# A change to a kernel

A Trainium2 kernel in raw Bass. Each change is traced through the code before it is run; then its result is given, and at the end why.

## The inputs

From the reference program:

~~~python
D_MODEL = 1024
BATCH = 1
SEQ = 256
DEPTH = 2
HEAD_DIM = 64
POOL_WIDTH = D_MODEL // 4
POOL_WINDOWS = (2, 4, 8, 16)
N_POOL_GROUPS = len(POOL_WINDOWS)
POOL_GROUP_DIM = POOL_WIDTH // N_POOL_GROUPS
CONV_WIDTH = (3 * D_MODEL) // 8
CONV_KERNEL = 31
SGU_WIDTH = D_MODEL - POOL_WIDTH - CONV_WIDTH
SGU_HEADS = SGU_WIDTH // HEAD_DIM
CHUNK = 128
D_MIX = POOL_WIDTH + CONV_WIDTH + SGU_WIDTH
D_IN = POOL_WIDTH + 2 * CONV_WIDTH + 2 * SGU_WIDTH
D_FF = ((8 * D_MODEL // 3 + 127) // 128) * 128
N_EXPERTS = 8
TOP_K = 2
D_FF_EXPERT = 7 * D_MODEL // 2
N_MOD = 6
EPS = 1e-6
CTX_LEN = 256
GRID_W = 64
HG_WIDTH = D_MODEL // 2
HG_DIM = 128
HG_HEADS = HG_WIDTH // HG_DIM
CHUNK_2 = 64
DA_WIDTH = D_MODEL // 4
DA_HEADS = 4
DA_V = DA_WIDTH // DA_HEADS
DA_QK = DA_V // 2
DA_QK_WIDTH = DA_HEADS * 2 * DA_QK
Q_BLOCK = 128
ROPE_THETA = 10000.0
ROPE_AXIS_DIM = DA_QK // 2
FT_WIDTH = D_MODEL // 4
FT_GROUPS = 4
MIX_WIDTH = HG_WIDTH + DA_WIDTH + FT_WIDTH
def setup_inputs(seed=0):
    out = dict(first_inputs(seed))
    for name, value in second_inputs(seed + 1).items():
        if name != "x":
            out[name + "_2"] = value
    return out
def setup_inputs(seed=0):
    import zlib
    import numpy as np
    out = dict(_drawn_inputs(seed))
    spreads = {}
    factors = {'conv_b': 5.903,
     'conv_ln_b': 4.011,
     'router_b': 4.011,
     'norm_g_2': 3.037,
     'hg_lb_logits_2': 8.0,
     'hg_onorm_2': 8.0,
     'da_subln_2': 8.0}
    for name, (base, spread) in spreads.items():
        noise = np.random.default_rng([zlib.crc32(name.encode()), seed]).standard_normal(out[name].shape)
        drawn = base * np.exp(spread * noise) if base else spread * noise
        out[name] = __import__('jax').numpy.asarray(drawn.astype(out[name].dtype))
    for name, factor in factors.items():
        out[name] = (out[name] * factor).astype(out[name].dtype)
    return out
~~~

## The kernel

This version passes the check below. Parts that the changes do not touch are left out, as marked.

~~~python
import math
from contextlib import ExitStack
import numpy as np
import concourse.bass as bass
from concourse import mybir
ALU = mybir.AluOpType
ACT = mybir.ActivationFunctionType
F32 = mybir.dt.float32
U8 = mybir.dt.uint8
I32 = mybir.dt.int32
AX_X = mybir.AxisListType.X
P = 128
D = 1024
# ... lines 14 to 18 left out
TAPS = 31
PAD = TAPS // 2
SGU_HEADS = 6
# ... lines 22 to 26 left out
E_ = 8
# ... lines 28 to 30 left out
HG = 512
HEADS = 4
# ... lines 33 to 36 left out
ATT_SCALE = 32 ** -0.5
# ... lines 38 to 41 left out
    def up(self, sem, by=1):
        s = id(sem)
        if self.it is None:
            self.n[s] = self.n.get(s, 0) + by
            return self.n[s]
        assert s in self.per, sem
        self.k[s] = self.k.get(s, 0) + by
        return self.it * self.per[s] + (self.n.get(s, 0) + self.k[s])
    def at(self, sem):
        s = id(sem)
        now = self.n.get(s, 0) + self.k.get(s, 0)
        return now if self.it is None else self.it * self.per[s] + now
# ... lines 54 to 66 left out
def on_vector(M, n):
    return M in (1, 3) or (M == 2 and n < 4)
def conds_of(M):
    return (0,) if M < 2 else (1, 2)
# ... lines 71 to 78 stand in the diff
    return 1 if T == 4 else 2
GROUP = 32
GROUPS = 3
CAP = GROUP * GROUPS
# ... lines 83 to 91 left out
def shape_constants():
# ... lines 93 to 106 left out
    for g, w in enumerate(POOL_WINDOWS):
# ... lines 108 to 136 left out
def program(nc, a, out, stages):
    ctx = ExitStack()
    with ctx:
# ... lines 140 to 166 left out
        st = sb("stats", [P, 64])
        eps = sb("eps", [P, 1])
# ... lines 169 to 242 left out
        g_tok = view(14336, 4, HG)
# ... lines 244 to 252 left out
        o_square = part(xn_flat, 1024, 2, HG)
# ... lines 254 to 265 left out
        onorm, subln = row_par[:, 0:P], row_par[:, P:P + 64]
        lam4 = row_par[:, 192:320]
        psum = ctx.enter_context(nc.psum_tensor("banks", [P, 8, 512], F32))
# ... lines 269 to 292 left out
        dve_link = sem("dve_link")
# ... lines 294 to 342 left out
        root_ready = sem("root_ready")
# ... lines 344 to 397 left out
        in_copied = sem("in_copied")
# ... lines 399 to 411 left out
        out_normed = sem("out_normed")
        out_turned = sem("out_turned")
        out_copied = sem("out_copied")
# ... lines 415 to 425 left out
        o_added = [sem(f"o_added{d}") for d in range(2)]
        SCAN = [(2, 3), (3, 2), (0, 1), (1, 0)]
        LAST = 3
# ... lines 429 to 435 stand in the diff
            return f_ch[:, t, FIRST[t], :]
        def o_bank(d):
            return psum[:, d, :]
# ... lines 439 to 448 left out
        def fourier_step(L, n):
            return (n % 2, n // 2) if n < 2 * T_OUT[L] else None
        def start_x(L):
            return sum(2 * T_OUT[m] for m in stages if m < L) + (TX if L >= 2 else 0)
# ... lines 453 to 471 left out
        T_OUT = [2, 2, 4, 2]
# ... lines 473 to 655 left out
        def banks(lo, n=1):
# ... lines 657 to 660 left out
        def _(pe):
# ... lines 662 to 670 left out
            def transpose(dst, src, n=P):
                return pe.transpose(dst, src, ident[0:n, 0:n])
# ... lines 673 to 718 left out
            def warm(n, bank):
                for _ in range(n):
                    pe.matmul(psum[:, bank, :], ones[:, :], ones[:, :].rearrange("p (o n) -> p o n", o=1).to_broadcast((P, 4, P)),
                              start=True, stop=True)
# ... lines 723 to 731 left out
            def turn_tile(t, bank, src=None):
                pe.wait_ge(xn_ready, c.up(xn_ready))
                for k in range(KC):
                    tr = transpose(psum[:, bank + k // 4, (k % 4) * P:(k % 4 + 1) * P],
                                   (xn[:, t % 2, :] if src is None else src)[:, k * P:(k + 1) * P])
                    if k < KC - 1:
                        tag(tr)
                tr.then_inc(xn_turned, 1)
# ... lines 740 to 752 left out
            def project(L, j, w, tiles, place, sem):
# ... lines 754 to 761 left out
            def mixer1(L):
# ... lines 763 to 774 left out
                for h in range(SGU_HEADS):
                    tr = transpose(psum[:, 2 + h // 4, (h % 4) * P:(h % 4 + 1) * P], sgu_raw[:, L * SGU_HEADS + h, :])
                    if h == 0:
                        tag(tr)
                tr.then_inc(sgu_turned, 1)
# ... lines 780 to 819 left out
            def out_proj1(L, w_out):
# ... lines 821 to 831 left out
                for n, (j, at) in enumerate(w_out):
# ... lines 833 to 854 left out
                owed.append(freed_of(L)[w[0]])
                warm(3, 7)
                turn_tile(0, 4)
# ... lines 858 to 878 stand in the diff
                W = T_OUT[L]
                units = [(t, h) for t in range(W) for h in range(HEADS)]
                tiles = [0]
                def tile_bank():
                    n = tiles[0]
                    tiles[0] += 1
                    if n >= 2:
                        pe.wait_ge(in_copied, c.up(in_copied))
# ... lines 887 to 897 left out
                def turn_weights(u):
                    t, h = units[u]
                    pe.wait_ge(attn_w, c.up(attn_w))
                    for kt in range(4 if t < TX else 2):
                        tr = transpose(psum[:, 6, kt * P:(kt + 1) * P], weights[:, u % 2, kt * P:(kt + 1) * P])
                    tr.then_inc(attn_wT, 1)
                def values(u):
# ... lines 905 to 909 left out
                    for n, kt in enumerate(kts):
# ... lines 911 to 956 left out
                for ch in range(4):
                    for t in range(4):
                        tr = transpose(psum[:, 2 + ch, t * P:(t + 1) * P], dqk[:, t, ch * P:(ch + 1) * P])
                tr.then_inc(dqk_turned, 1)
# ... lines 961 to 994 left out
                pe.wait_ge(in_copied, c.up(in_copied, 2))
                pay(0)
                within = W - gates_before(W)
                def gate_part(n, lv):
# ... lines 999 to 1001 left out
                    first = 2 * (len(of) * n + of.index(lv))
                    for at in (first, first + 1):
                        i, k = divmod(at, KC)
                        if k == 0 and i >= 2:
                            pe.wait_ge(in_copied, c.up(in_copied))
# ... lines 1007 to 1041 left out
                def turn_keys(n, d, decayed):
# ... lines 1043 to 1045 left out
                    for h in range(HEADS):
                        tr = transpose(turn_bank(d)[:, h * P:(h + 1) * P], k_dec[:, n % 2, d, h * P:(h + 1) * P])
                    tr.then_inc(kd_turned[d], 1)
                def new_state(n, d):
                    t = SCAN[n][d]
                    pe.wait_ge(kd_ready[d], c.up(kd_ready[d]))
                    for h in range(HEADS):
# ... lines 1053 to 1055 left out
                def outputs(n, d):
# ... lines 1057 to 1062 left out
                    if n and SCAN[n - 1][d] < W:
                        pe.wait_ge(o_added[d], c.up(o_added[d]))
                    for h in range(HEADS):
                        at = slice(h * P, (h + 1) * P)
# ... lines 1067 to 1071 left out
                warm(W, 2)
                for t in range(W):
                    pe.wait_ge(out_normed, c.up(out_normed))
                    if t >= 2:
                        pe.wait_ge(out_copied, c.up(out_copied))
                    for j in range(2):
                        tr = transpose(psum[:, 6 + t % 2, j * P:(j + 1) * P], od_tok[:, t, j * P:(j + 1) * P])
                    tr.then_inc(out_turned, 1)
                for n, step in enumerate(SCAN):
                    decayed = [c.up(sem) if n else 0 for sem in level_qk]
                    for lv in reversed(range(LEVELS)):
# ... lines 1083 to 1095 left out
                        if n == 0 and lv == 2:
                            pe.wait_ge(out_copied, c.up(out_copied, 2))
                        gate_part(n, lv)
                for d in range(2):
                    outputs(LAST, d)
# ... lines 1101 to 1118 stand in the diff
                ffT, _ = ff_space(T)
                with_gu, with_down = mods_of_ffn(L)
                waiting = []
                def ride(loads):
# ... lines 1123 to 1136 left out
                def turn_waiting():
                    while waiting:
                        mods_turn(*waiting.pop(0), 7)
                _, hb_tok = cover_space(T)
# ... lines 1141 to 1147 stand in the diff
                                       start=(k == 0), stop=(k == KC - 1))
# ... lines 1149 to 1157 stand in the diff
                first_u = 2 * len(js)
                for b in range(len(js), 11):
                    j = take(L)
                    for cc in range(2):
# ... lines 1162 to 1167 left out
                        for half, dst in enumerate(ff_banks(u, T)):
# ... lines 1169 to 1177 left out
                        if n == 0:
                            pe.wait_ge(hb_done, hidden + 4)
                            for at, (first, t) in enumerate(cover_tiles(T)):
                                for h in range(2):
                                    lo = (2 * first + h) * T * P + t * P
                                    tr = transpose(psum[:, 4 + lo // 512, lo % 512:lo % 512 + P],
                                                   hb_tok[:, at, h * P:(h + 1) * P])
                            tr.then_inc(cover_turned, 1)
# ... lines 1186 to 1198 left out
                gated = T_OUT[L]
                for s, (n, kb) in enumerate(DOWN):
# ... lines 1201 to 1204 left out
                    for t in range(T):
# ... lines 1206 to 1209 left out
                        bank = down_bank(T, n, t)
# ... lines 1211 to 1259 left out
            def turn_pick():
                pe.wait_ge(chosen, c.up(chosen))
                for ab in range(2):
                    for t in range(TX):
                        tr = transpose(psum[:, 7, (2 * ab + t) * P:(2 * ab + t + 1) * P], pick_w[:, t, ab * P:(ab + 1) * P])
                tr.then_inc(pick_turned, 1)
# ... lines 1266 to 1371 left out
            for n, (height, lo) in enumerate(PACKS):
                tr = transpose(psum[:, 6, lo:lo + height], packs[0:height, n, :], height)
            for n in range(2 * CC):
                tr = transpose(psum[:, 7, n * TAPS:(n + 1) * TAPS], conv_raw[0:TAPS, n * P:(n + 1) * P], TAPS)
            tr.then_inc(packs_turned, 1)
# ... lines 1377 to 1413 left out
        YS, YR = 8, 16
# ... lines 1415 to 1420 left out
        def _(act):
            c = Count()
            def link(ins, sem=None):
                sem = sem or act_link
                ins.then_inc(sem, 1)
                act.wait_ge(sem, c.up(sem))
            def copy_rows(bank):
                act.wait_ge(rows_ready, c.up(rows_ready))
                act.activation(rows[:, :], psum[:, bank, :], ACT.Copy).then_inc(rows_copied, 1)
# ... lines 1430 to 1434 left out
            def copy_gate_rows():
                act.wait_ge(gate_spread, c.up(gate_spread))
                for n in range(2):
                    r = slice(64 * n, 64 * n + 64)
                    ins = act.activation(gate_rows[r, :], psum[r, 2 + n, :], ACT.Copy)
                ins.then_inc(gate_ready, 1)
            def square(src, junk, at, done=ss_ready):
                act.activation(junk, src, ACT.Square, accum_out=st[:, at:at + 1]).then_inc(done, 1)
                act.wait_ge(done, c.up(done))
            def deviation(t, junk):
                square(x[:, t, :], junk, SS + t)
                act.activation(st[:, RS + t:RS + t + 1], st[:, SS + t:SS + t + 1], ACT.Sqrt, bias=eps[:, :], scale=1.0 / D)\
                    .then_inc(root_ready, 1)
# ... lines 1448 to 1450 left out
            def y_square(done, t, n, bank):
                act.wait_ge(done, c.up(done))
                square(psum[:, bank, :], junk_of[2][:, 0:512], YS + 2 * t + n, y_squared)
                first = st[:, YS + 2 * t:YS + 2 * t + 1]
                if n == 0:
                    act.activation(first, first, ACT.Identity, bias=eps[:, :], scale=1.0 / D)
                else:
                    act.activation(st[:, YR + t:YR + t + 1], st[:, YS + 2 * t + 1:YS + 2 * t + 2], ACT.Sqrt, bias=first,
                                   scale=1.0 / D).then_inc(root_ready, 1)
            def norm_copy(L, i, t, bank):
                act.wait_ge(xn_turned, c.up(xn_turned))
                s = t // TX if L >= 2 else 0
                for k in range(KC // 2, KC):
                    ins = act.activation(hT[:, k, t * P:(t + 1) * P], psum[:, bank + 1, (k - 4) * P:(k - 3) * P],
# ... lines 1465 to 1475 stand in the diff
                        c.up(w_out_done, 2)
                        if t:
                            norm_copy(L, 1, t - 1, 4)
                        x_root(t, junk_of[L])
            def mixer1(L):
# ... lines 1481 to 1486 left out
                act.activation(st[:, VR:VR + TX], st[:, AGG + 1:AGG + 2 * TX:2], ACT.Sqrt, bias=eps[:, :])\
                    .then_inc(root_ready, 1)
# ... lines 1489 to 1504 left out
                for j in range(2):
                    ins = act.activation(mixT[:, j, 0:SEQ], psum[:, j, 0:SEQ], ACT.Copy,
                                         scale=cols[:, 96 + 2 * L + j:97 + 2 * L + j])
# ... lines 1508 to 1511 left out
                act.activation(lnw[:, 1, :], psum[:, 7, 0:SEQ], ACT.Sqrt, bias=eps[:, :], scale=1.0 / CONV_W)\
                    .then_inc(root_ready, 1)
# ... lines 1514 to 1516 left out
                for ch in range(CC):
                    g, b = 96 + 10 + 3 * L + ch, 96 + 16 + 3 * L + ch
                    ins = act.activation(mixT[:, 2 + ch, 0:SEQ], conv_y[:, ch, :], ACT.Silu,
                                         bias=cols[:, b:b + 1], scale=cols[:, g:g + 1])
# ... lines 1521 to 1523 left out
            def mixer2(L):
                W = T_OUT[L]
                units = W * HEADS
                def copied(dst, f):
                    act.wait_ge(proj, c.up(proj))
                    act.activation(dst, psum[:, tiles[0] % 2, 0:dst.shape[1]], f).then_inc(in_copied, 1)
                    c.up(in_copied)
                    tiles[0] += 1
                def attention(u):
                    if u < units:
# ... lines 1534 to 1536 left out
                        N = 512 if u // HEADS < TX else SEQ
                        for m in range(2):
                            ins = act.activation(probs[:, m, 0:N], psum[:, 2 + 2 * (u % 2) + m, 0:N], ACT.Exp,
                                                 bias=st[:, NMX[u % 2] + m:NMX[u % 2] + m + 1], scale=ATT_SCALE,
                                                 accum_out=st[:, DEN[u % 2] + m:DEN[u % 2] + m + 1])
                        ins.then_inc(attn_exp, 1)
                    if 0 <= u - 2 < units:
                        act.wait_ge(attn_wT, c.up(attn_wT))
                        n = 4 if (u - 2) // HEADS < TX else 2
                        act.activation(wT[:, (u - 2) % 2, 0:n, :].rearrange("p k q -> p (k q)"),
                                       psum[:, 6, 0:n * P], ACT.Copy).then_inc(attn_wT_sb, 1)
                    if 3 <= u < units + 3 and (u - 3) % HEADS == HEADS - 1:
                        act.wait_ge(attn_o, c.up(attn_o, HEADS))
                        act.activation(od_tok[:, (u - 3) // HEADS, :], psum[:, 7, 0:256], ACT.Copy).then_inc(attn_o_sb, 1)
                tiles = [0]
                for n, (b, t) in enumerate(FIRST_TILES[L]):
                    if n in TURNED_IN[L]:
                        norm_copy(L, 0, TURNED_IN[L][n], 6 if L == 3 else 4)
# ... lines 1555 to 1560 left out
                act.activation(st[:, LAM:LAM + 2], st[:, LAM:LAM + 2], ACT.Exp).then_inc(lam_exp, 1)
                for d in range(2):
                    for h in range(HEADS):
                        n = 4 * d + h
                        act.wait_ge(proj, c.up(proj))
                        act.activation(f_ch[:, :, d, h * P:(h + 1) * P],
                                       psum[:, tiles[0] % 2, :].rearrange("p (t n) -> p t n", t=4), ACT.Sigmoid)\
                            .then_inc(in_copied, 1)
                        c.up(in_copied)
                        tiles[0] += 1
# ... lines 1571 to 1577 left out
                for h in range(HEADS):
                    copied(qT_of[L][:, h, :], ACT.Silu)
                    attention(12 + h)
                attention(16)
                attention(17)
                for t in range(gates_before(W)):
# ... lines 1584 to 1595 stand in the diff
                            .then_inc(out_copied, 1)
                heads_root(64)
                heads = lambda ap: ap.rearrange("p (h n) -> p h n", h=HEADS)
                def keys(n):
                    for d, t in enumerate(SCAN[n]):
                        act.activation(k_dec[:, n % 2, d, :], f_ch[:, t, d, :], ACT.Identity, bias=ones[:, 0:1], scale=-1.0)\
# ... lines 1602 to 1604 left out
                act.wait_ge(in_copied, c.at(in_copied))
                keys(0)
                keys(1)
                heads_out(2, 4, 6)
                for n, step in enumerate(SCAN):
# ... lines 1610 to 1615 left out
                    for d in range(2):
                        if step[d] < W:
                            act.wait_ge(level_put[d], c.up(level_put[d], LEVELS - STRIP_LEVEL))
                            for b in range(4):
                                r = slice(STRIP * b, STRIP * (b + 1))
                                ins = act.activation(heads(scores[r, n % 2, d, :])[:, :, r], near_scores[r, n % 2, d, :]
                                                     .rearrange("p (h n) -> p h n", h=HEADS), ACT.Copy)
# ... lines 1623 to 1626 left out
                    for lv in (1, 0):
                        for d in range(2):
                            if step[d] < W:
# ... lines 1630 to 1633 left out
                                for b in range(1 << lv):
                                    key, query = 2 * m * b + m * d, 2 * m * b + m * (1 - d)
                                    ins = act.activation(
                                        heads(scores[key:key + m, n % 2, d, :])[:, :, query:query + m],
                                        level_bank(d, lv)[key:key + m, 0:HEADS * m].rearrange("p (h n) -> p h n", h=HEADS),
                                        ACT.Copy)
                                ins.then_inc(far_scores[d], 1)
                    for i in range(gates_within(n - 1, W), gates_within(n, W)):
# ... lines 1642 to 1651 stand in the diff
                sg_tok, _ = cover_space(T)
                def copy_groups(i):
                    for M, n in mods_of_step(L, i - 1) if i else ():
                        if on_vector(M, n) and n % 4 == 3:
                            copy_rows(sum_bank(L, i))
                    for M, n in mods_of_step(L, i):
                        if not on_vector(M, n) and n % 4 == 3:
# ... lines 1659 to 1665 stand in the diff
                for b in range(11):
                    if (L, b) == (2, 7):
                        act.wait_ge(bounds_exp_in, 1)
                        logits_of = cols[:, 118:134]
# ... lines 1670 to 1682 left out
                if L == 0:
# ... lines 1684 to 1687 left out
                    for t in range(TX):
                        norm_copy(1, 0, t, (2, 4)[t])
                else:
# ... lines 1691 to 1694 left out
                    for t in range(T):
                        y_square(down_done, t, 1, down_bank(T, 1, t))
                        if L == 2:
                            if t >= 2:
                                norm_copy(3, 0, t - 2, 6)
                            x_root(t, junk_of[2])
            def moe(batch):
                def upper_half():
                    act.wait_ge(gathered, c.up(gathered, 2))
                    for k in range(KC // 2, KC):
                        ins = act.activation(ex_hT[:, k, :], psum[:, 4 + k // 2, (k % 2) * 2 * CAP:(k % 2 + 1) * 2 * CAP],
                                             ACT.Identity, bias=shift_col(1, 1, k, 0), scale=acol[:, 1, 1, 0, k:k + 1])
                    ins.then_inc(ex_act, 2)
                upper_half()
                def expert(half, last=False):
# ... lines 1710 to 1713 left out
                    if half and not last:
# ... lines 1715 to 1767 left out
        def _(dve):
# ... lines 1769 to 1772 left out
            def link(ins, sem=None):
                sem = sem or dve_link
                ins.then_inc(sem, 1)
                dve.wait_ge(sem, c.up(sem))
            def mods_to_columns(M, groups, bank):
                for g in groups:
                    lo = turned_at(M, g)
                    at = lambda ap: ap.rearrange("p (b q) s -> p q b s", q=4)
                    bias = cols[:, 134 + 48 * M + 16 * g:134 + 48 * M + 16 * (g + 1)].rearrange("p (n o) -> p n o", o=1)
# ... lines 1782 to 1841 left out
            def inverse(at):
                dve.wait_ge(root_ready, c.up(root_ready))
                link(dve.reciprocal(st[:, at:at + 1], st[:, at:at + 1]))
            def norm(t, dst=None):
                inverse(RS + t)
                TS(xn[:, t % 2, :] if dst is None else dst, x[:, t, :], st[:, RS + t:RS + t + 1], None, ALU.mult)\
                    .then_inc(xn_ready, 1)
            def norm_copy(L, i, t, bank):
                dve.wait_ge(xn_turned, c.up(xn_turned))
                s = t // TX if L >= 2 else 0
                for k in range(KC // 2):
                    ins = TS(hT[:, k, t * P:(t + 1) * P], psum[:, bank, k * P:(k + 1) * P],
                             acol[:, L % 2, i, s, k:k + 1], shift_col(L, i, k, s), ALU.mult, ALU.add)
                ins.then_inc(hT_dve, 1)
            def gated_add(done, t, n, bank):
                dve.wait_ge(done, c.up(done))
                at = slice(n * 512, (n + 1) * 512)
                link(TT(prod, psum[:, bank, :], gate_bc[:, 0, at], ALU.mult))
# ... lines 1860 to 1865 left out
            def gate_half(done, t, n, bank):
                dve.wait_ge(y_squared, c.up(y_squared))
                at = slice(n * 512, (n + 1) * 512)
                ins = TT(ybuf[:, t, at], psum[:, bank, :], gate_bc[:, t // TX, at], ALU.mult)
# ... lines 1870 to 1873 left out
            def normed_add(t):
                inverse(YR + t)
                STT(x[:, t, :], ybuf[:, t, :], st[:, YR + t:YR + t + 1], x[:, t, :], ALU.mult, ALU.add).then_inc(x_ready, 1)
# ... lines 1877 to 1887 stand in the diff
                    norm(t)
            def mixer1(L):
                dve.wait_ge(proj, c.up(proj, 2))
# ... lines 1891 to 1910 left out
                for t in range(TX):
                    dve.wait_ge(proj, c.up(proj))
                    link(dve.bn_stats(st[:, BN:BN + 6], psum[:, 4 + t, 0:SGU_W]))
                    dve.bn_aggr(st[:, AGG + 2 * t:AGG + 2 * t + 2], st[:, BN:BN + 6]).then_inc(var_ready, 1)
# ... lines 1915 to 1917 left out
                dve.wait_ge(root_ready, c.up(root_ready))
                link(dve.reciprocal(st[:, VR:VR + TX], st[:, VR:VR + TX]))
                if L == 0:
                    dve.wait_ge(late_in, LATE)
                for t in range(TX):
                    v = psum[:, 4 + t, 0:SGU_W]
                    link(TS(v_n[:, t, :], v, st[:, AGG + 2 * t:AGG + 2 * t + 1], st[:, VR + t:VR + t + 1],
# ... lines 1925 to 1935 left out
                for t in range(TX):
                    at = slice(t * P, (t + 1) * P)
# ... lines 1938 to 1952 left out
                dve.wait_ge(root_ready, c.up(root_ready))
# ... lines 1954 to 1960 left out
            def mixer2(L):
                W = T_OUT[L]
                X = lambda ap: ap.rearrange("p (o n) -> p o n", o=1)
                copied = c.at(in_copied)
                c.up(in_copied, len(FIRST_TILES[L]))
                for t in range(TX):
                    dve.wait_ge(in_copied, copied + FIRST_TILES[L].index((0, t)) + 1)
# ... lines 1968 to 1984 left out
                tmp = rope_tmp[:, 0, 0:64].rearrange("p (a d) -> p a d", a=2)
                link(TT(tmp, pairs[:, :, 0, :], pairs[:, :, 1, :], ALU.mult))
                dve.reduce_sum(st[:, LAM:LAM + 2], tmp, AX_X).then_inc(lam_in, 1)
                link(TS(subln, subln, 1.0 - LAM_INIT[L - 2], None, ALU.mult))
                dve.wait_ge(lam_exp, c.up(lam_exp))
                link(TT(st[:, LAM + 2:LAM + 3], st[:, LAM + 1:LAM + 2], st[:, LAM:LAM + 1], ALU.subtract))
                link(TS(st[:, LAM + 2:LAM + 3], st[:, LAM + 2:LAM + 3], -LAM_INIT[L - 2], None, ALU.add))
# ... lines 1992 to 1995 left out
                def attention_max(u):
                    N = 512 if u // HEADS < TX else SEQ
                    dve.wait_ge(attn_scores, c.up(attn_scores))
                    lo, mx, nmx = 2 + 2 * (u % 2), MX[u % 2], NMX[u % 2]
                    link(dve.reduce_max(st[:, mx:mx + 2], psum[:, lo:lo + 2, 0:N], AX_X))
                    TS(st[:, nmx:nmx + 2], st[:, mx:mx + 2], -ATT_SCALE, None, ALU.mult).then_inc(attn_max, 1)
                def attention_weights(u):
                    N = 512 if u // HEADS < TX else SEQ
                    dve.wait_ge(attn_exp, c.up(attn_exp))
                    r, d = RDEN[u % 2], DEN[u % 2]
                    link(dve.reciprocal(st[:, r:r + 2], st[:, d:d + 2]))
                    link(TT(st[:, r + 1:r + 2], st[:, r + 1:r + 2], st[:, LAM + 2:LAM + 3], ALU.mult))
                    if u >= 2:
                        dve.wait_ge(attn_wT, c.up(attn_wT))
                    link(TS(weights[:, u % 2, 0:N], probs[:, 0, 0:N], st[:, r:r + 1], None, ALU.mult))
# ... lines 2011 to 2020 stand in the diff
                def attention_squares(t):
                    dve.wait_ge(attn_o_sb, c.up(attn_o_sb))
                    head_squares(t, od_tok[:, t, :], od_square)
                units = W * HEADS
                for n in range(16):
# ... lines 2026 to 2028 left out
                    if n < 8:
                        if L == 3:
                            dve.wait_ge(in_copied, c.at(in_copied) + 1)
                            forget(n // 4, n % 4)
                        c.up(in_copied)
                        if fourier_step(L, n):
                            c.up(in_copied)
                    if n < units:
                        attention_weights(n)
# ... lines 2038 to 2047 stand in the diff
                        ins = TT(o, o, X(gain).to_broadcast((P, HEADS, width)), ALU.mult)
                        if times is not None:
                            link(ins)
                            ins = TT(tok(t), tok(t), times[:, t, :], ALU.mult)
                        ins.then_inc(out_normed, 1)
                c.up(attn_wT, 2)
                attention_squares(W - 1)
                head_norm(lambda t: od_tok[:, t, :], 64, subln, None)
                dve.wait_ge(in_copied, c.at(in_copied))
                if L == 3:
                    dve.wait_ge(forget_ready, c.up(forget_ready, 8))
                c.up(in_copied, W)
                qT = qT_of[L]
                heads = lambda ap: ap.rearrange("p (h n) -> p h n", h=HEADS)
                near = lambda ap: ap.rearrange("p (h n) -> p h n", h=HEADS)
# ... lines 2063 to 2067 left out
                def start_pair(n):
                    for d, t in enumerate(SCAN[n]):
# ... lines 2070 to 2073 left out
                def whole(n, d):
                    lo = HG - 8 + 4 * (n % 2)
                    return block_prod[:, d, lo:lo + HEADS]
                def level(n, d, lv):
# ... lines 2078 to 2100 left out
                    if want and lv >= STRIP_LEVEL:
                        s = near(near_scores[:, n % 2, d, :])
                        ps = level_bank(d, lv)
                        if lv == LEVELS - 1:
                            diag = eye[:, :].rearrange("p (o n) -> p o n", o=1).to_broadcast((P, HEADS, STRIP))
# ... lines 2106 to 2110 left out
                        mask = X(masks[:, d, lv - STRIP_LEVEL, :]).to_broadcast((P, HEADS, STRIP))
# ... lines 2112 to 2118 left out
                def update_state(n, d):
                    dve.wait_ge(state_ps[d], c.up(state_ps[d]))
                    for h in range(HEADS):
# ... lines 2122 to 2127 left out
                def add_outputs(n, d):
                    t = SCAN[n][d]
                    dve.wait_ge(scan_o[d], c.up(scan_o[d]))
                    if n in (0, 2):
                        ins = dve.tensor_copy(o_tile(t), o_bank(d))
                    else:
                        ins = TT(o_tile(t), o_tile(t), o_bank(d), ALU.add)
                    ins.then_inc(o_added[d], 1)
                for n, step in enumerate(SCAN):
# ... lines 2137 to 2142 left out
                                if SCAN[n - 1][d] < W:
                                    add_outputs(n - 1, d)
                                update_state(n - 1, d)
                for d in range(2):
# ... lines 2147 to 2162 stand in the diff
            def ffn(L, T):
                ffT, sg = ff_space(T)
# ... lines 2165 to 2171 stand in the diff
                    lo, hi = bounds[:, :, 0, :], bounds[:, :, 1, :]
                    if step == 0:
                        link(TT(bound_tmp, lo, hi, ALU.max))
                        TT(lo, lo, bound_tmp, ALU.subtract)
                        TT(hi, hi, bound_tmp, ALU.subtract).then_inc(bounds_exp_in, 1)
                    else:
                        dve.wait_ge(bounds_exp, 1)
                        link(TT(bound_tmp, lo, hi, ALU.add))
                        link(dve.reciprocal(bound_tmp, bound_tmp))
# ... lines 2181 to 2186 left out
                vector_mods(cover_loads(T) - 1, slice(0, 1))
                for u in range(2 * cover_loads(T), FFC):
# ... lines 2189 to 2192 left out
                    if u % 2 == 0:
                        vector_mods(u // 2 - 1, slice(1, None))
                    elif u < FFC - 1:
                        vector_mods(u // 2, slice(0, 1))
                for i in range(10, 11 + len(DOWN)):
                    vector_mods(i, slice(None))
# ... lines 2199 to 2209 left out
                for t in range(T):
# ... lines 2211 to 2213 left out
                    if L == 2 and t >= 2:
                        norm_copy(3, 0, t - 2, 6)
                    if L < 3:
                        norm(t)
                if L == 0:
                    for t in range(T):
                        norm_copy(1, 0, t, (2, 4)[t])
            def route():
# ... lines 2222 to 2231 left out
                bias = router_bias[:, :].rearrange("p (o e) -> p o e", o=1).to_broadcast((P, TX, E_))
# ... lines 2233 to 2366 left out
            for L in stages:
# ... lines 2368 to 2373 left out
                if L == 1:
# ... lines 2375 to 2381 left out
                    dve.tensor_copy(st[:, 60:61], eps[:, :]).then_inc(last_y_copied, 1)
# ... lines 2383 to 2435 left out
~~~

## The check

Each version is built for the chip and then run in the instruction-level simulator with its race detector on. The run must end, and the outputs must be finite and agree with the reference within bounds. A version can fail by a data race, a semaphore race, a deadlock, NaN or inf, wrong values, a read of memory that it has not written, or a refusal by the build. The simulator fills memory that was never written with NaN and refuses most reads of bytes that still belong to an earlier tile.

## Change 1, to the kernel above

~~~diff
--- before.py
+++ after.py
@@ -71,8 +71,10 @@
 FIRST_TILES = {2: [(0, 2), (0, 3), (1, 2), (0, 0), (0, 1), (1, 3), (1, 0), (1, 1)],
                3: [(b, t) for b in range(2) for t in range(4)]}
 TURNED_IN = {2: {2: 0, 3: 1}, 3: {0: 2, 1: 3}}
+def out_order(T):
+    return (2, 3, 0, 1) if T == 4 else (0, 1)
 def cover_tiles(T):
-    return [(0, t) for t in range(4)] if T == 4 else [(b, t) for t in range(2) for b in range(2)]
+    return [(0, t) for t in out_order(4)] if T == 4 else [(b, t) for t in range(2) for b in range(2)]
 def cover_turn(T):
     return 2 if T == 4 else 1
 def cover_loads(T):
@@ -429,7 +431,7 @@
         FIRST = {2: 0, 3: 1, 0: 0, 1: 1}
         MX, NMX, DEN, RDEN, LAM, HS = (24, 52), (26, 54), (28, 56), (30, 58), 32, 36
         def out_bank(L, n, t):
-            return (4, 0, 2, 6)[t] + n if L >= 2 and T_OUT[L] == 4 else (4, 6)[t] + n if L >= 2 else ((0, 1), (6, 2))[t][n]
+            return (2, 6, 4, 0)[t] + n if L >= 2 and T_OUT[L] == 4 else (4, 6)[t] + n if L >= 2 else ((0, 1), (6, 2))[t][n]
         def down_bank(T, n, t):
             return ((4, 5, 0, 1), (2, 3, 4, 5))[n][t] if T == 4 else 2 + 2 * n + t
         def o_tile(t):
@@ -858,21 +860,32 @@
                 rows(1, 1, conv).then_inc(w_out_done, 1)
                 owed.append(freed_of(L)[w[1]])
                 tile_in()
+            def turn_heads(tiles, bank):
+                for i, t in enumerate(tiles):
+                    pe.wait_ge(out_normed, c.up(out_normed))
+                    for h in range(HEADS):
+                        tr = transpose(psum[:, bank + i, h * P:(h + 1) * P], o_tile(t)[:, h * P:(h + 1) * P])
+                    tr.then_inc(out_turned, 1)
             def out_proj(L):
                 j = [take(L), take(L)]
-                for t in range(T_OUT[L]):
+                order = out_order(T_OUT[L])
+                for i, t in enumerate(order):
+                    if T_OUT[L] == 4 and i == 1:
+                        turn_heads(order[2:], 6)
+                    if T_OUT[L] == 4 and i == 2:
+                        pe.wait_ge(out_copied, c.up(out_copied, 2))
                     for n in range(2):
                         for k in range(KC):
                             mm = pe.matmul(psum[:, out_bank(L, n, t), :], mixT[:, k, t * P:(t + 1) * P], ring[j[n]][:, k, :],
                                            start=(k == 0), stop=(k == KC - 1))
                             if k < KC - 1:
                                 tag(mm)
-                            if t and n and k == 3:
-                                if t >= 2:
+                            if i and n and k == 3:
+                                if i >= 2:
                                     tile_in()
-                                turn_tile(t - 1, 4)
+                                turn_tile(order[i - 1], 4)
                         mm.then_inc(w_out_done, 1)
-                        if t == T_OUT[L] - 1:
+                        if i == T_OUT[L] - 1:
                             owed.append(freed_of(L)[j[n]])
                 tile_in()
             def mixer2(L):
@@ -1101,18 +1114,14 @@
                 pe.wait_ge(in_copied, c.up(in_copied, 2))
                 for s in range(W // 2):
                     spread((6, 2)[s], diag_mix[:, s, :, :])
-                for d in range(2):
-                    pe.wait_ge(o_added[d], c.up(o_added[d]))
-                warm(6 if W == 4 else 5, 0)
-                for t in range(W):
-                    if t:
-                        warm(1, 0)
-                    pe.wait_ge(out_normed, c.up(out_normed))
-                    if t >= 2:
-                        pe.wait_ge(out_copied, c.up(out_copied))
-                    for h in range(HEADS):
-                        tr = transpose(psum[:, 4 + t % 2, h * P:(h + 1) * P], o_tile(t)[:, h * P:(h + 1) * P])
-                    tr.then_inc(out_turned, 1)
+                if W == 2:
+                    for d in range(2):
+                        pe.wait_ge(o_added[d], c.up(o_added[d]))
+                    warm(5, 0)
+                else:
+                    for d in range(2):
+                        c.up(o_added[d])
+                turn_heads(out_order(W)[:2], 4)
                 pe.wait_ge(out_copied, c.up(out_copied, 2))
                 pe.wait_ge(gate_ready, c.up(gate_ready, W // 2))
             def ffn(L, T):
@@ -1141,7 +1150,7 @@
                 hidden = c.at(hb_done)
                 js = [take(L) for _ in range(cover_loads(T))]
                 for n, (b, t) in enumerate(cover_tiles(T)):
-                    if t == T - 1 and b == 0:
+                    if t == out_order(T)[-1] and b == 0:
                         tile_in()
                     for k in range(KC):
                         mm = pe.matmul(psum[:, n, :], hT[:, k, t * P:(t + 1) * P], ring[js[b]][:, k, :],
@@ -1149,9 +1158,9 @@
                         if k < KC - 1:
                             tag(mm)
                         if n == cover_turn(T) and k == 3:
-                            turn_tile(T - 1, 4)
+                            turn_tile(out_order(T)[-1], 4)
                     mm.then_inc(gu_done, 1)
-                    if t == T - 1:
+                    if t == out_order(T)[-1]:
                         owed.append(freed_of(L)[js[b]])
                 for loads in with_gu[:len(js)]:
                     ride(loads)
@@ -1465,11 +1474,12 @@
                                          ACT.Identity, bias=shift_col(L, i, k, s), scale=acol[:, L % 2, i, s, k:k + 1])
                 ins.then_inc(hT_act, 1)
             def out_norm(L):
-                for t in range(T_OUT[L]):
+                order = out_order(T_OUT[L])
+                for i, t in enumerate(order):
                     if L >= 2:
                         y_square(w_out_done, t, 0, out_bank(L, 0, t))
-                        if t:
-                            norm_copy(L, 1, t - 1, 4)
+                        if i:
+                            norm_copy(L, 1, order[i - 1], 4)
                         y_square(w_out_done, t, 1, out_bank(L, 1, t))
                         x_root(t, junk_of[2])
                     else:
@@ -1584,12 +1594,12 @@
                     copied(g_tok[:, t, :], ACT.Silu)
                 attention(18)
                 c.up(attn_w)
-                def heads_root(width):
+                def heads_root(width, first=0, tiles=W):
                     act.wait_ge(head_ss, c.up(head_ss))
-                    act.activation(st[:, HS:HS + 4 * W], st[:, HS:HS + 4 * W], ACT.Sqrt, bias=eps[:, :], scale=1.0 / width)\
-                        .then_inc(root_ready, 1)
-                def heads_out(n, lo, bank):
-                    for t in range(W):
+                    at = slice(HS + 4 * first, HS + 4 * (first + tiles))
+                    act.activation(st[:, at], st[:, at], ACT.Sqrt, bias=eps[:, :], scale=1.0 / width).then_inc(root_ready, 1)
+                def heads_out(n, lo, bank, tiles=range(W)):
+                    for t in tiles:
                         act.wait_ge(out_turned, c.up(out_turned))
                         act.activation(mixT[:, lo:lo + n, t * P:(t + 1) * P],
                                        psum[:, bank + t % 2, 0:n * P].rearrange("p (c t) -> p c t", c=n), ACT.Copy)\
@@ -1642,10 +1652,14 @@
                         act.wait_ge(proj, c.up(proj))
                         act.activation(g_tok[:, gates_before(W) + i, :], gate_bank(i), ACT.Silu).then_inc(in_copied, 1)
                         c.up(in_copied)
+                first = out_order(W)[0]
+                heads_root(P, first, 2)
                 for s in range(W // 2):
                     copy_gate(s, (6, 2)[s])
-                heads_root(P)
-                heads_out(4, 0, 4)
+                heads_out(4, 0, 4, (first, first + 1))
+                if W == 4:
+                    heads_root(P, 0, 2)
+                    heads_out(4, 0, 6, (0, 1))
                 out_norm(L)
             def ffn(L, T):
                 ffT, sg = ff_space(T)
@@ -1659,7 +1673,7 @@
                             copy_rows(6)
                 for n in range(4):
                     if n == cover_turn(T):
-                        norm_copy(L, 1, T - 1, 4)
+                        norm_copy(L, 1, out_order(T)[-1], 4)
                     act.wait_ge(gu_done, c.up(gu_done))
                     act.activation(sg_tok[:, n, :], psum[:, n, 0:GU], ACT.Silu).then_inc(silu_done, 1)
                 loads = cover_loads(T)
@@ -1877,11 +1891,12 @@
                 c.up(x_ready)
             def out_norm(L):
                 dve.wait_ge(gate_ready, c.up(gate_ready, max(T_OUT[L] // 2, 1)))
-                for t in range(T_OUT[L]):
+                order = out_order(T_OUT[L])
+                for i, t in enumerate(order):
                     step = gated_add if L < 2 else gate_half
                     step(w_out_done, t, 0, out_bank(L, 0, t))
-                    if t:
-                        norm_copy(L, 1, t - 1, 4)
+                    if i:
+                        norm_copy(L, 1, order[i - 1], 4)
                     step(w_out_done, t, 1, out_bank(L, 1, t))
                     if L >= 2:
                         normed_add(t)
@@ -2011,10 +2026,10 @@
                     STT(weights[:, u % 2, 0:N], probs[:, 1, 0:N], st[:, r + 1:r + 2], weights[:, u % 2, 0:N],
                         ALU.mult, ALU.add).then_inc(attn_w, 1)
                 four = lambda ap: ap.rearrange("p (h n) -> p h n", h=HEADS)
-                def head_squares(t, tok, tmp):
+                def head_squares(t, tok, tmp, last=W - 1):
                     link(TT(tmp, tok, tok, ALU.mult))
                     ins = dve.reduce_sum(st[:, HS + 4 * t:HS + 4 * t + 4], four(tmp), AX_X)
-                    if t == W - 1:
+                    if t == last:
                         ins.then_inc(head_ss, 1)
                     else:
                         link(ins)
@@ -2038,10 +2053,11 @@
                     if n % HEADS == HEADS - 1 and 1 <= n // HEADS < W:
                         attention_squares(n // HEADS - 1)
                 c.up(in_copied, 8)
-                def head_norm(tok, width, gain, times):
+                def head_norm(tok, width, gain, times, tiles=range(W)):
                     dve.wait_ge(root_ready, c.up(root_ready))
-                    link(dve.reciprocal(st[:, HS:HS + 4 * W], st[:, HS:HS + 4 * W]))
-                    for t in range(W):
+                    at = slice(HS + 4 * tiles[0], HS + 4 * (tiles[-1] + 1))
+                    link(dve.reciprocal(st[:, at], st[:, at]))
+                    for t in tiles:
                         r = st[:, HS + 4 * t:HS + 4 * t + 4].rearrange("p (h o) -> p h o", o=1).to_broadcast((P, HEADS, width))
                         o = four(tok(t))
                         link(TT(o, o, r, ALU.mult))
@@ -2147,16 +2163,22 @@
                     dve.wait_ge(level_put[d], c.at(level_put[d]))
                 for s in range(W // 2):
                     diagonal(diag_mix[:, s, :, :], L, 0, s)
+                dve.wait_ge(in_copied, c.at(in_copied))
+                added = [c.up(o_added[d], W) for d in range(2)]
+                if W == 4:
+                    for d in range(2):
+                        dve.wait_ge(o_added[d], added[d] - 1)
+                    for t in (2, 3):
+                        head_squares(t, o_tile(t), o_square[:, 1, :], 3)
                 for d in range(2):
                     add_outputs(LAST, d)
-                c.up(o_added[0], 3 if L == 2 else 1)
-                c.up(o_added[1], 3 if L == 2 else 1)
+                if W == 4:
+                    head_norm(o_tile, P, onorm, g_tok, (2, 3))
                 for d in range(2):
-                    dve.wait_ge(o_added[d], c.up(o_added[d]))
-                dve.wait_ge(in_copied, c.at(in_copied))
-                for t in range(W):
-                    head_squares(t, o_tile(t), o_square[:, t % 2, :])
-                head_norm(o_tile, P, onorm, g_tok)
+                    dve.wait_ge(o_added[d], added[d])
+                for t in (0, 1):
+                    head_squares(t, o_tile(t), o_square[:, t, :], 1)
+                head_norm(o_tile, P, onorm, g_tok, (0, 1))
                 for s in range(W // 2):
                     diagonal(diag_ffn[:, s, :, :], L, 1, s)
                 out_norm(L)
@@ -2165,7 +2187,7 @@
                 sg_tok, hb_tok = cover_space(T)
                 for n in range(4):
                     if n == cover_turn(T):
-                        norm_copy(L, 1, T - 1, 4)
+                        norm_copy(L, 1, out_order(T)[-1], 4)
                     dve.wait_ge(silu_done, c.up(silu_done))
                     TT(hb_tok[:, n, :], sg_tok[:, n, :], psum[:, n, GU:2 * GU], ALU.mult).then_inc(hb_done, 1)
                 def lower_bounds(step):
~~~

### Trace

**Step 1. Hunks in order.**
1. `out_order(T)` is new: (2,3,0,1) for T = 4, else (0,1). `cover_tiles(4)` follows it.
2. `out_bank` for T = 4 becomes tile 2→4,5; tile 3→0,1; tile 0→2,3; tile 1→6,7, by `(2, 6, 4, 0)[t] + n`.
3. PE gains `turn_heads`; `out_proj` runs in the new order, with `turn_heads((0,1), 6)` before the second tile and an `out_copied` wait of 2 before the third.
4. PE end of `mixer2`: the `o_added` wait and `warm` stay for W = 2 only; for W = 4 the counts advance without a wait; `turn_heads(first two, 4)`.
5. PE `ffn`: last tile is `out_order(T)[-1]`.
6. ACT `out_norm`, `heads_root`, `heads_out`, tail of `mixer2`, `ffn`.
7. DVE `out_norm`, `head_squares`, `head_norm`, tail of `mixer2`, `ffn`.

**Step 2. Which tiles are final, and when.** `SCAN = [(2, 3), (3, 2), (0, 1), (1, 0)]`. Tiles 2 and 3 get their copies at n = 0 and their adds at n = 1; tiles 0 and 1 at n = 2 and 3. `add_outputs(n - 1, d)` runs in iteration n, so tiles 2 and 3 are finished in iteration 2. Before the tail three `add_outputs` per direction have been issued for W = 4. `added = c.up(o_added[d], W)` moves the count by 4, and `added[d] - 1` is the third increment, that of n = 2. The third increment of one in-order engine follows the n = 1 add. At that wait the fourth is not yet issued, so exactly three can have met it. Tiles 2 and 3 are final for `head_squares`. For W = 2 only steps 2 and 3 run `add_outputs` (tile < W), hence two increments per direction; `up(…, 2)` fits the old 1 + 1. The old W = 4 count was 3 + 1 = 4. Counts agree.

**Step 3. `o_added` on PE.** `outputs(n, d)` waits `o_added[d]` when `n and SCAN[n - 1][d] < W`. For W = 4 that is n = 1, 2, 3: three ups. The tail adds the fourth by `c.up(o_added[d])`, without a wait. Are banks 0 and 1 (`o_bank(d)`) rewritten before the last `add_outputs` has read them? For W = 4 the old `warm(6, 0)` is gone. The next writer of bank 0 is `out_proj` for tile 3 (i = 1), whose banks are 0 and 1. Before it PE executes `turn_heads(order[2:], 6)`, waiting two more `out_normed`. Those come from DVE's `head_norm(…, (0, 1))`, which follows the final adds and the `o_added` waits. So banks 0 and 1 are free by then. This closes.

**Step 4. `turn_heads(…, 4)` and banks 4, 5.** PE waits `out_normed` for tile 2, then writes bank 4; for tile 3, bank 5. The old code wrote 4 + t % 2, also under `out_normed`. What reads banks 4 and 5 beforehand? The layout of `level_bank`, `turn_bank` and the state banks is in left-out lines. The old `out_normed` came after the last `add_outputs`; the new one for tiles 2, 3 comes after `add_outputs(LAST, d)` in DVE order too: `head_norm(…, (2, 3))` is placed after that loop. DVE has thus waited `scan_o[d]` for LAST, and PE has issued those outputs. ACT reads of score banks for n = 3 precede `scores`, which PE's outputs need. So earlier users are finished in the same sense as before.

**Step 5. PE spread and gate banks.** `spread((6, 2)[s], diag_mix[:, s])` writes 6,7 and 2,3 for W = 4. ACT `copy_gate(s, …)` reads them and signals `gate_ready`, and PE waits `gate_ready` by W // 2 before leaving `mixer2`. `turn_heads((0,1), 6)` writes 6 and 7 afterwards. Bank 6 is free.
ACT order changed: `heads_root(P, 2, 2)` before `copy_gate`. `heads_root` waits `head_ss`, made by DVE's squares of tiles 2, 3. Does DVE wait for `gate_ready` before that? Only in `out_norm`, later. DVE's `diagonal` for `diag_mix` precedes the squares. No cycle.

**Step 6. `head_ss` and `root_ready`.** DVE squares tiles 2, 3 with `last=3`: increment at t = 3. ACT `heads_root` takes it, sqrt on `HS+8 : HS+16`, increments `root_ready`. DVE `head_norm` (2,3) waits it, reciprocal over `HS + 8 : HS + 16`. Then squares 0, 1 with `last=1` write `HS … HS+8`; the second `heads_root(P, 0, 2)` covers `HS:HS+8`. For W = 2: `first = 0`, `tiles` = 2; `heads_root(P, 0, 2)` once; `(0, 1)` once. Default `heads_root(64)` covers W tiles, same as before. Counters are paired: W = 4 has two of each.

**Step 7. `out_normed`, `out_turned`, `out_copied`.** DVE emits tiles 2, 3, 0, 1; PE takes two then two; ACT `heads_out(4, 0, 4, (2, 3))` reads bank 4 + t % 2 = 4, 5, matching `bank + i`. `heads_out(4, 0, 6, (0, 1))` reads 6, 7, matching. PE waits `out_copied` 2 at the `mixer2` end and 2 at i = 2. Four in all. For the old code, W = 4: two single waits and then 2: four as well. W = 2: two and two.

**Step 8. Does `out_proj` collide or deadlock for T = 4?** PE order: i = 0, tile 2, banks 4, 5. The transposes there were copied (`out_copied` 2 waited). ACT wants `out_turned` 3 and 4, reached after tile 2's matmuls; PE's `turn_heads` wants `out_normed` 3 and 4 from DVE, which needs `root_ready` from ACT's second `heads_root`, reached after `heads_out` of tiles 2, 3. DVE squares 0, 1 wait `o_added`, its own. No cycle. Then i = 1, tile 3, banks 0, 1: at n = 1, k = 3, `turn_tile(2, 4)` writes 4, 5.
`turn_tile` waits `xn_ready`, which DVE gives in `norm(2)` after `normed_add(2)`; DVE reached `out_norm` only after `head_norm (0,1)` and `diagonal(diag_ffn)`. ACT likewise squares tile 2 after `heads_out`. `gate_half` reads 4 and 5 before `norm`, so they are free. No need from PE beyond tile 2 and `turn_heads(order[2:], 6)`, which PE executes before this `turn_tile`. Good.

**Step 9. i = 2, tile 0, banks 2, 3.** PE waits `out_copied` 2, so `mixT` columns 0–255 are written. Banks 2, 3 were copied by `copy_gate(1, 2)`, covered by `gate_ready`. At n = 1, k = 3: `tile_in()` then `turn_tile(3, 4)` rewrites 4, 5 after `norm_copy` of tile 2. `tile_in`'s body is left out; it formerly ran for t >= 2 and at the end, the same trip count. i = 3, tile 1, banks 6, 7: read by ACT `heads_out`, waited through `out_copied`. `turn_tile(0, 4)`.

**Step 10. `xn` parity.** `xn[:, t % 2, :]` in order 2, 3, 0, 1 uses slots 0, 1, 0, 1. `norm(0)` overwrites slot 0 after `turn_tile(2)`: DVE `norm_copy(…, 2)` waited `xn_turned` in trip i = 1 before. Parity holds. The ACT junk and `st` columns are per t.

**Step 11. `o_square` overlap.** `o_square = part(xn_flat, 1024, 2, HG)`, slot 1 of `xn` perhaps. Squares for 2 and 3 both use `o_square[:, 1, :]`: `link(TT)`, then `reduce_sum`; for t = 2 the reduce is linked, so t = 3 is ordered. Then squares 0 use slot 0, and slot 1 is rewritten for tile 1; its earlier reader, the t = 3 reduce, carried `head_ss`, and DVE has since waited `root_ready`, behind ACT's wait on it.
Why slot 1 for both? Slot 0 may alias something live at the earlier moment, such as the scan's buffers; now the squares run before the last `add_outputs`, while PE may still read scan operands. What slot 1 aliases is in left-out lines 246–252.

**Step 12. Buffer `g_tok` and `in_copied`.** `dve.wait_ge(in_copied, c.at(in_copied))` moved earlier, before the squares. ACT emits its last gates before `heads_root`, in iteration n = 3, and needs only `proj` from PE. PE's `gate_part` runs before `outputs(LAST)`. DVE has no pending duty for it other than `level` work already issued. PE waits `in_copied` 2 before `spread`, satisfied likewise. No cycle.

**Step 13. Gate and `o_tile` storage.** `o_tile(t)` returns `f_ch[:, t, FIRST[t], :]` for some tiles. `head_norm` on tiles 2, 3 writes in place after the last adds. ACT's `keys` reads of `f_ch` end earlier, since `o_tile` was already overwritten at n = 0. The `mixT` write of tiles 0, 1 columns occurs while PE reads columns of tile 3: disjoint.

**Step 14. FFN.** `cover_tiles(4)` = tiles 2, 3, 0, 1 into banks 0–3. `turn_tile(1, 4)` at n = 2, k = 3, before n = 3 needs `hT` tile 1: `tile_in` fires when t == 1 and b == 0, n = 3. Bank n: gu n = 0 writes bank 0, holding tile 3's projection, read in i = 1; n = 2 writes bank 2 (tile 0) and n = 3 bank 3. PE's final `tile_in` in `out_proj` presumably waits for tile 0's `norm_copy`, which both engines issue after the first half of tile 1, and that follows all reads of tile 0's and tile 3's banks. In the old order banks 0–3 were likewise tiles 1 and 2. Banks 4, 5 for `turn_tile(1)`: tile 0's copies are finished.
Consumers: the silu into `sg_tok[:, n]` and `hb_tok[:, n]` are by n; the later transpose uses `enumerate(cover_tiles(T))` as `at` with `t` for the column. Consistent. For T = 2, `out_order(2)[-1]` = 1 = T − 1. Bank 6, 7 after `out_proj`: tile 1's, where the old code had tile 3's (6, 7), both the last.

**Step 15. Weighing.** Every printed counter, bank and column agrees. The riskiest access is the early square into `o_square[:, 1, :]`, whose alias is left out; the next is bank 0 without the old `o_added` wait, closed by `turn_heads(order[2:], 6)` waiting `out_normed`. The forecast is a pass, with some doubt over the hidden alias.

Verdict before the run: it passes the check (chance of passing: 73 in 100).

### Result

The version passed the check.

## Why change 1 passed

A near version failed with a data race:

~~~text
RaceCondition: Single-core race (core 0)
READ(sb_arena) without proper synchronization with prior op WRITE(sb_arena) which is DVE instruction #1707, but this READ is only synchronized with DVE instructions through #1704.
Prior Instruction I-19502 : DVE TensorTensor wait:S[scan_o1]>=6 out=[dt.float32@sb_arena_set+4096:[[16384, 128], [1, 512]]] in=[dt.float32@sb_arena_set+4096:[[16384, 128], [1, 512]], dt.float32@banks_set+512:[[4096, 128], [1, 512]]] op=AluOpType.add  update:S[o_added1]++1
[cut]
~~~

From that version to this one:

~~~diff
--- before.py
+++ after.py
@@ -2165,5 +2165,5 @@
                     diagonal(diag_mix[:, s, :, :], L, 0, s)
                 dve.wait_ge(in_copied, c.at(in_copied))
-                added = [c.up(o_added[d], 3 if L == 2 else 1) for d in range(2)]
+                added = [c.up(o_added[d], W) for d in range(2)]
                 if W == 4:
                     for d in range(2):
~~~

The place most easily broken is the count in DVE's tail. `added = [c.up(o_added[d], W) for d in range(2)]` must equal the adds issued: each direction runs `add_outputs` four times when W = 4 and twice when W = 2. Totals are 4 after L = 2 and 6 after L = 3, so `dve.wait_ge(o_added[d], added[d])` waits for the last in-place add before `head_squares` reads that tile.

The near version counted 3, then 1: its targets were 3 and 4. In L = 3 the value 4 was already reached in L = 2, so the wait held nothing. The message fits: the add waits `S[scan_o1]>=6`, which is L = 3's last (4 + 2), in direction 1. The cut message does not print the reader; likely it is the first `TT(tmp, tok, tok, ALU.mult)` of `head_squares`. In L = 2 the short target was likely hidden by the waits inside `head_norm(o_tile, P, onorm, g_tok, (2, 3))`, which follow the last adds.

The rule is a read after a write on the same engine needs a wait or an explicit drain. The message reports a read not ordered after a DVE write, and the Trainium skill's VectorE page says the DRAIN alone does not make such a read safe. The old code had `c.up(o_added[0], 3 if L == 2 else 1)` plus one more `c.up` in the wait.

On a chip. No chip run of this version is shown, and a pass in the simulator leaves that open.

The trace in hindsight. The forecast was right. Step 2 decided it: it matched W to the increments, four and two per direction, and it placed the n = 1 add before the third increment. It did not carry the total to 6 in L = 3, where a short count fails.

Step 13 is false in "for some tiles": the printed `o_tile(t)` returns `f_ch[:, t, FIRST[t], :]` for every tile. Step 11 is imprecise in "left-out lines 246–252": the marker says 244 to 252. Step 10 is false in calling the ACT junk per t: `y_square` and `x_root(t, junk_of[2])` pass the same `junk_of[2]` for every tile; only the `st` columns are per t.

Step 11's reason for slot 1 is a guess. Steps 4, 9, 11 and 14 rest on left-out code (bank helpers, `tile_in`, the `xn_flat` alias); the pass settles those doubts for the simulator only.

To carry over. When a change merges or moves a semaphore's count advance, sum it per layer against the increments actually issued, and carry the total into the next layer, where an old surplus can meet a short target.
